# A change to a kernel

A Trainium2 kernel in raw Bass. Each change is traced through the code before it is run; then its result is given, and at the end why.

## The inputs

From the reference program:

~~~python
D_MODEL = 1024
BATCH = 1
SEQ = 256
DEPTH = 2
NSA_HEADS = 8
NSA_GROUPS = 2
NSA_HPG = NSA_HEADS // NSA_GROUPS
NSA_DK = 64
NSA_DV = 64
CMP_BLOCK = 32
CMP_STRIDE = 16
SLC_BLOCK = 64
N_SELECT = 16
WINDOW = 512
MLA_HEADS = 8
MLA_NOPE = 64
MLA_ROPE = 32
MLA_V = 64
MLA_Q_RANK = 384
MLA_KV_RANK = 256
ROPE_THETA = 10000.0
D_FF = 2816
N_MOD = 9
Q_BLOCK = 128
NORM_EPS = 1e-6
IN_SPLITS = (
    NSA_HEADS * NSA_DK,
    NSA_GROUPS * NSA_DK,
    NSA_GROUPS * NSA_DV,
    NSA_GROUPS * NSA_DK,
    NSA_GROUPS * NSA_DV,
    NSA_GROUPS * NSA_DK,
    NSA_GROUPS * NSA_DV,
    3 * NSA_HEADS,
    MLA_Q_RANK,
    MLA_KV_RANK,
    MLA_ROPE,
    2 * D_MODEL,
)
IN_TOTAL = sum(IN_SPLITS)
DEPTH_2 = 1
CONV_WIDTH = 512
CONV_K = 3
N_HEADS = 8
HEAD_DIM = 64
ATTN_WIDTH = N_HEADS * HEAD_DIM
N_GROUPS = 4
EXPERTS_PER_GROUP = 8
N_EXPERTS = N_GROUPS * EXPERTS_PER_GROUP
TOP_K_IN_GROUP = 2
D_EXPERT = 256
EPS = 1e-6
_drawn_inputs = setup_inputs
def setup_inputs(seed=0):
    out = dict(first_inputs(seed))
    for name, value in second_inputs(seed + 1).items():
        if name != "x":
            out[name + "_2"] = value
    return out
def setup_inputs(seed=0):
    import zlib
    import numpy as np
    out = dict(_drawn_inputs(seed))
    spreads = {}
    factors = {'cmpk_pe': 4.185,
     'mla_q_norm': 8.0,
     'mla_kv_norm': 8.0,
     'norm1_w_2': 5.949,
     'b_forget_2': 35.576,
     'q_norm_w_2': 56.18,
     'k_norm_w_2': 54.486,
     'norm2_w_2': 26.826,
     'b_router_group_2': 39.31,
     'b_router_expert_2': 52.04}
    for name, (base, spread) in spreads.items():
        noise = np.random.default_rng([zlib.crc32(name.encode()), seed]).standard_normal(out[name].shape)
        drawn = base * np.exp(spread * noise) if base else spread * noise
        out[name] = __import__('jax').numpy.asarray(drawn.astype(out[name].dtype))
    for name, factor in factors.items():
        out[name] = (out[name] * factor).astype(out[name].dtype)
    return out
~~~

## The kernel

This version passes the check below. Parts that the changes do not touch are left out, as marked.

~~~python
import numpy as np
from contextlib import ExitStack
import concourse.bass as bass
from concourse import mybir
F32 = mybir.dt.float32
F32R = mybir.dt.float32r
BF16 = mybir.dt.bfloat16
ALU = mybir.AluOpType
ACT = mybir.ActivationFunctionType
AX = mybir.AxisListType
P = 128
S = 256
T = S // P
D = 1024
KD = D // P
DEPTH = 2
HEADS = 8
DH = 64
GROUPS = 2
F_UNIT = 256
D_FF = 2816
FFN_UNITS = D_FF // F_UNIT
EXPERTS = 32
EXPERT_GROUPS = 4
PER_GROUP = EXPERTS // EXPERT_GROUPS
CMP_BLOCK, CMP_STRIDE = 32, 16
N_CMP = S // CMP_STRIDE - 1
Q_RANK, KV_RANK, ROPE, NOPE = 384, 256, 32, 64
QK = NOPE + ROPE
EPS = 1e-6
MASKED = -1e30
BLK = 2048
UNIT = 3 * BLK
MIX_IN_UNITS, MERGE_UNITS = 6, 3
LAYER_UNITS = 2 * FFN_UNITS + MIX_IN_UNITS + MERGE_UNITS
HYB_IN_UNITS = 7
HYB_U0 = DEPTH * LAYER_UNITS
MOE_U0 = HYB_U0 + HYB_IN_UNITS + MERGE_UNITS
ALL_UNITS = MOE_U0 + EXPERTS
ADA_COLS = 256
ADA_STEPS = 3 * D // ADA_COLS
# ... lines 42 to 51 left out
V_C, V_BADA, V_N1, V_N2, V_CONV, V_QN, V_KN, V_BF, V_BR = np.cumsum(
    [0, 16, STAGES * 24, 8, 8, 12, 1, 1, 8]).tolist()
V_ALL = V_BR + 36
# ... lines 55 to 58 left out
def program(nc, stream, ada, consts, vecs, layer_vecs, cmp_w1, fnorm, x_in, out):
    ctx = ExitStack()
    with ctx:
        def sb(name, shape, dt=F32):
            return ctx.enter_context(nc.sbuf_tensor(name, shape, dt))
        def sem(name):
            return ctx.enter_context(nc.semaphore(name))
# ... lines 66 to 69 left out
        uT_hi = sb("uT_hi", [P, KD, S], F32R)
        uT_lo = sb("uT_lo", [P, KD, S], F32R)
        gate_bc = sb("gate_bc", [P, D])
# ... lines 73 to 75 left out
        vec = sb("vec", [P, V_ALL])
        c_act = sb("c_act", [P, 16])
        lvec = sb("lvec", [P, L_ALL])
        modf = sb("modf", [P, 24])
# ... lines 80 to 83 left out
        arena = sb("arena", [P, 11520])
        def at(off, *shape, parts=P):
            n = int(np.prod(shape))
            v = arena[0:parts, off:off + n]
            if len(shape) == 2:
                return v.rearrange("p (a b) -> p a b", a=shape[0])
            if len(shape) == 3:
                return v.rearrange("p (a b c) -> p a b c", a=shape[0], b=shape[1])
            if len(shape) == 4:
                return v.rearrange("p (a b c d) -> p a b c d", a=shape[0], b=shape[1], c=shape[2])
            return v
        def rat(off, a, b):
            return r_arena[:, off:off + a * b].rearrange("p (a b) -> p a b", a=a)
        ident = cst[:, K_ID:K_ID + 128]
# ... lines 98 to 107 left out
        ss, ms, sq, rstd = stat[:, 0:2], stat[:, 2:4], stat[:, 4:6], stat[:, 6:8]
# ... lines 109 to 115 left out
        xn, uTf, diag = at(0, T, D), at(2048, KD, S), at(4096, KD, P)
# ... lines 117 to 139 left out
        gates_m = at(4096, T, 2 * D)
        y, ytmp = at(0, T, D), at(2048, T, 2, 512)
        cqT_hi, cqT_lo = rat(0, 5, S), rat(1280, 5, S)
        oT_hi = [rat(0, 4, S), rat(2048, 4, S)]
        oT_lo = [rat(1024, 4, S), rat(3072, 4, S)]
        yT_hi, yT_lo = rat(0, 8, S), rat(2048, 8, S)
        fn_bc = at(4096, D)
        xcb = at(0, T, 1536)
        qkv = at(4096, T, HYB_QKV)
        gates_h = at(7168, T, 2 * D)
        f_row = at(11264, T, 8)
        f_e, f_l, f_cum = at(11280, T, 8), at(11296, T, 8), at(11312, T, 8)
        nlogf = at(11328, T, 8)
# ... lines 153 to 172 left out
        ACC, GU, HT, MOD = bank[0:4], bank[4:6], bank[6], bank[7]
        landed = [sem(f"block_landed{j}") for j in range(3)]
        hi_ready = [sem(f"block_hi{j}") for j in range(3)]
        lo_ready = [sem(f"block_lo{j}") for j in range(3)]
        used = [sem(f"block_used{j}") for j in range(3)]
        x_landed, cst_landed, fn_landed = sem("x_landed"), sem("cst_landed"), sem("fn_landed")
        lvec_landed, out_landed = sem("lvec_landed"), sem("out_landed")
        ada_landed = [sem("ada_landed0"), sem("ada_landed1")]
        first_landed = [sem(f"first_landed{i}") for i in range(5)]
        c_ready, ada_chain, ada_ready = sem("c_ready"), sem("ada_chain"), sem("ada_ready")
        mod_step, mod_ready = sem("mod_step"), sem("mod_ready")
# ... lines 184 to 190 stand in the diff
        w_done, w_evac_a, w_evac_v = sem("w_done"), sem("w_evac_a"), sem("w_evac_v")
        lat_ss, lat_ms, lat_sq, lat_ready = sem("lat_ss"), sem("lat_ms"), sem("lat_sq"), sem("lat_ready")
        nsa_gate_ready = sem("nsa_gate_ready")
        cqT_psum, cqT_hi_done, cqT_ready = sem("cqT_psum"), sem("cqT_hi_done"), sem("cqT_ready")
        q_psum, ks_psum, kw_psum, c_psum = sem("q_psum"), sem("ks_psum"), sem("kw_psum"), sem("c_psum")
        q_ready, ks_ready, kw_ready, blocks_ready = sem("q_ready"), sem("ks_ready"), sem("kw_ready"), sem("blocks_ready")
        hidc_psum, hidc_ready, kvc_psum, kvc_ready = sem("hidc_psum"), sem("hidc_ready"), sem("kvc_psum"), sem("kvc_ready")
        uq_psum, uk_psum, uv_psum = sem("uq_psum"), sem("uk_psum"), sem("uv_psum")
        uq_copied, uk_copied, uv_ready, rope_done = sem("uq_copied"), sem("uk_copied"), sem("uv_ready"), sem("rope_done")
        qm_psum, km_psum, qm_ready, km_ready = sem("qm_psum"), sem("km_psum"), sem("qm_ready"), sem("km_ready")
        cs_psum, cs_ready, cp_exp, cp_psum, cp_ready, co_psum, co_done = (
            sem("cs_psum"), sem("cs_ready"), sem("cp_exp"), sem("cp_psum"), sem("cp_ready"), sem("co_psum"), sem("co_done"))
        sc_done, bias_done, nmax_done, exp_done = sem("sc_done"), sem("bias_done"), sem("nmax_done"), sem("exp_done")
        pt_psum, pt_copied_a, pt_copied_v, pv_done, o_done = (
            sem("pt_psum"), sem("pt_copied_a"), sem("pt_copied_v"), sem("pv_done"), sem("o_done"))
        oT_psum, oT_hi_done, oT_ready = sem("oT_psum"), sem("oT_hi_done"), sem("oT_ready")
        pa_psum, ya_done, pb_psum, y_ready = sem("pa_psum"), sem("ya_done"), sem("pb_psum"), sem("y_ready")
        yT_psum, yT_hi_done, yT_ready = sem("yT_psum"), sem("yT_hi_done"), sem("yT_ready")
        u_ready, uc_psum, uc_ready, b_psum, ya_f32, ya_hi_done = (
            sem("u_ready"), sem("uc_psum"), sem("uc_ready"), sem("b_psum"), sem("ya_f32"), sem("ya_hi_done"))
        f_exp, f_exp_in, f_ln, f_ln_in, logf_ready, fcum_psum, fcum_ready = (
            sem("f_exp"), sem("f_exp_in"), sem("f_ln"), sem("f_ln_in"), sem("logf_ready"), sem("fcum_psum"), sem("fcum_ready"))
        qkn_ms, qkn_sq, qkn_ready, kh_psum, kh_ready = (
            sem("qkn_ms"), sem("qkn_sq"), sem("qkn_ready"), sem("kh_psum"), sem("kh_ready"))
        r_psum, r_exp_in, r_exp, comb_ready = sem("r_psum"), sem("r_exp_in"), sem("r_exp"), sem("comb_ready")
        first_ready = sem("first_ready")
# ... lines 217 to 225 left out
        def _(sp):
            sp.dma_start(cst[:, :], consts).then_inc(cst_landed, 16)
            sp.dma_start(vec[:, :], vecs).then_inc(cst_landed, 16)
            for st in range(ADA_STEPS):
# ... lines 230 to 235 left out
                if st >= ADA_STEPS - 3:
                    j = st - (ADA_STEPS - 3)
                    sp.dma_start(raw[:, j * BLK:(j + 1) * BLK], stream[0, j]).then_inc(landed[j], 16)
            def load(u, j):
                sp.wait_ge(lo_ready[j], u)
                sp.dma_start(raw[:, j * BLK:(j + 1) * BLK], stream[u, j]).then_inc(landed[j], 16)
# ... lines 242 to 252 left out
        def _(pool):
# ... lines 254 to 256 left out
            def step(pair, slot, c0, ahead):
# ... lines 258 to 264 left out
                nc.gpsimd.tensor_tensor(w[:, 0:4], w[:, 0:4], w[:, 4:8], ALU.add).then_inc(ada_chain, 1)
                pool.wait_ge(ada_chain, done * 3 + 2)
                nc.gpsimd.tensor_tensor(w[:, 0:2], w[:, 0:2], w[:, 2:4], ALU.add).then_inc(ada_chain, 1)
                pool.wait_ge(ada_chain, done * 3 + 3)
                pool.wait_ge(mod_step, n + 1)
                nc.gpsimd.tensor_tensor(ada_sum[:, :], w[:, 0], w[:, 1], ALU.add).then_inc(ada_ready, 1)
# ... lines 271 to 273 left out
            pool.wait_ge(mod_step, ADA_STEPS + 1)
# ... lines 275 to 287 left out
        def _(act):
            def split(u, js):
                for j in js:
                    act.wait_ge(landed[j], 16 * u + 16)
                    act.wait_ge(used[j], u + 1)
                    act.activation(w_hi[:, j * BLK:(j + 1) * BLK], raw[:, j * BLK:(j + 1) * BLK],
                                   ACT.Copy).then_inc(hi_ready[j], 1)
            def rms_squares(q):
# ... lines 296 to 312 stand in the diff
                act.wait_ge(used[1], u + 2)
                act.activation(act_g[:, 1], GU[1][:, 0:F_UNIT], ACT.Silu).then_inc(silu_done, 1)
            def h_split(f):
                act.wait_ge(hT_psum, f + 1)
                act.activation(hT_hi[:, :, :], HT[:, :].rearrange("p (f s) -> p f s", f=2), ACT.Copy).then_inc(hT_hi_done, 1)
            def ffn(u0, f0, n, more):
                split(u0 + 1, (0,))
                silu(u0, f0)
                split(u0 + 1, (1,))
                split(u0, (2,))
                with act.Fori(1, n if more else n - 1) as i:
                    h_split(f0 + i - 1)
                    split(u0 + i + 1, (0,))
                    silu(u0 + i, f0 + i)
                    split(u0 + i + 1, (1,))
                    split(u0 + i, (2,))
                if not more:
                    h_split(f0 + n - 2)
                    silu(u0 + n - 1, f0 + n - 1)
                    split(u0 + n - 1, (2,))
                h_split(f0 + n - 1)
            def merge(u0, m, gates):
                split(u0, (2,))
                split(u0 + 1, (0,))
                split(u0 + 1, (1, 2))
                split(u0 + 2, (0,))
                for b in range(4):
                    act.wait_ge(yT_psum, 4 * m + b + 1)
                    act.activation(yT_hi[:, 2 * b:2 * b + 2], bank[4 + b if b < 3 else 0][:, :].rearrange("p (k s) -> p k s", k=2),
                                   ACT.Copy).then_inc(yT_hi_done, 1)
                split(u0 + 2, (1,))
                split(u0 + 2, (2,))
                split(u0 + 3, (0, 1))
# ... lines 346 to 354 left out
            def jobs_run(j0, jobs):
                job_exp(j0, jobs, 0)
                job_exp(j0, jobs, 1)
                for j, (kind, qt, g) in enumerate(jobs):
# ... lines 359 to 361 left out
                    act.activation(pT[j % 2][:, 0], bank[4][:, :].rearrange("p (h q) -> p h q", h=4), ACT.Copy).then_inc(pt_copied_a, 1)
# ... lines 363 to 365 left out
            act.activation(c_act[:, :], vec[:, V_C:V_C + 16], ACT.Silu).then_inc(c_ready, 1)
            for j in range(2):
                act.wait_ge(landed[j], 16)
                act.activation(w_hi[:, j * BLK:(j + 1) * BLK], raw[:, j * BLK:(j + 1) * BLK], ACT.Copy).then_inc(hi_ready[j], 1)
            with act.Fori(0, DEPTH) as l:
                u_mix = l * LAYER_UNITS + FFN_UNITS
# ... lines 372 to 380 left out
                act.activation(proj[:, 0, 0:512], bank[0][:, :], ACT.Copy).then_inc(w_evac_a, 1)
                act.activation(proj[:, :, 512:768], bank[2][:, :].rearrange("p (t c) -> p t c", t=T), ACT.Copy).then_inc(w_evac_a, 1)
# ... lines 383 to 389 left out
                act.activation(lsq, lms, ACT.Sqrt).then_inc(lat_sq, 1)
# ... lines 391 to 393 left out
                act.activation(proj[:, 0, 768:1280], bank[3][:, :], ACT.Copy).then_inc(w_evac_a, 1)
                act.activation(proj[:, :, 1280:1536], bank[5][:, :].rearrange("p (t c) -> p t c", t=T), ACT.Copy).then_inc(w_evac_a, 1)
# ... lines 396 to 398 left out
                act.activation(vsw[:, 0], bank[0][:, 184:440], ACT.Copy).then_inc(w_evac_a, 1)
                act.wait_ge(lvec_landed, l * 32 + 32)
                for b, cs in enumerate(((0, 1), (2, 3), (4,))):
                    act.wait_ge(cqT_psum, l * 3 + b + 1)
                    for i, c in enumerate(cs):
                        e = act.activation(cqT_hi[:, c], bank[2 + b][:, i * S:(i + 1) * S], ACT.Copy,
                                           scale=lvec[:, L_QN + c:L_QN + c + 1])
                    e.then_inc(cqT_hi_done, 1)
                for b in range(2):
                    act.wait_ge(q_psum, l * 2 + b + 1)
                    act.activation(qT[:, 2 * b:2 * b + 2], bank[5 + b][:, :].rearrange("p (c s) -> p c s", c=2), ACT.Copy,
                                   scale=DH ** -0.5).then_inc(q_ready, 1)
                act.wait_ge(ks_psum, l + 1)
                act.activation(kT[0][:, :, :], bank[0][:, :].rearrange("p (g s) -> p g s", g=2), ACT.Copy).then_inc(ks_ready, 1)
# ... lines 413 to 419 left out
                for b in range(4):
                    act.wait_ge(uq_psum, l * 4 + b + 1)
                    act.activation(q_tok[:, b // 2, 4 * (b % 2):4 * (b % 2) + 4].rearrange("p h c -> p (h c)"), bank[b][:, 0:384],
                                   ACT.Copy).then_inc(uq_copied, 1)
                for b in range(4):
                    act.wait_ge(qm_psum, l * 4 + b + 1)
                    act.activation(qkT_m[0:QK, 0, 2 * b:2 * b + 2], bank[b][0:QK, :].rearrange("p (h s) -> p h s", h=2),
                                   ACT.Copy).then_inc(qm_ready, 1)
# ... lines 428 to 430 left out
                act.activation(pT_cmp[:, :, :], bank[2][:, :].rearrange("p (a q) -> p a q", a=4), ACT.Copy).then_inc(cp_ready, 1)
# ... lines 432 to 435 left out
                act.activation(gates_m[:, 1, 0:512], bank[1][:, :], ACT.Sigmoid).then_inc(w_evac_a, 1)
                for m in (4, 5):
                    split(u_mix + m, (0, 1, 2))
                    b0, c0 = (3, 512) if m == 4 else (0, 1280)
# ... lines 440 to 445 left out
                for b in range(4):
                    act.wait_ge(oT_psum, l * 4 + b + 1)
                    act.activation(oT_hi[b // 2][:, 2 * (b % 2):2 * (b % 2) + 2], bank[3 + b][:, :].rearrange("p (c s) -> p c s", c=2),
                                   ACT.Copy).then_inc(oT_hi_done, 1)
# ... lines 450 to 452 left out
            q6, n6 = 3 * DEPTH, 3 * DEPTH
            act.wait_ge(x_ready, 2 * q6 + 2)
            act.dma_start(fn_bc, fnorm).then_inc(fn_landed, 16)
# ... lines 456 to 459 left out
            for m in range(HYB_IN_UNITS):
# ... lines 461 to 463 left out
                b0, n2 = 3 * (m % 2), 256 if m < 6 else 8
                if m < 4:
                    dst, c0 = (xcb, 768 * m) if m < 2 else (qkv, 768 * (m - 2))
                    act.activation(dst[:, 0, c0:c0 + 512], bank[b0][:, :], ACT.Copy).then_inc(w_evac_a, 1)
                    act.activation(dst[:, :, c0 + 512:c0 + 768], bank[b0 + 2][:, :].rearrange("p (t c) -> p t c", t=T),
                                   ACT.Copy).then_inc(w_evac_a, 1)
# ... lines 470 to 475 left out
                else:
# ... lines 477 to 479 left out
                    act.activation(gates_h[:, :, c0 + 512:c0 + 512 + n2],
                                   bank[b0 + 2][:, 0:2 * n2].rearrange("p (t c) -> p t c", t=T), ACT.Sigmoid).then_inc(w_evac_a, 1)
# ... lines 482 to 484 left out
            act.activation(qk_ss, qk_ss, ACT.Sqrt).then_inc(qkn_sq, 1)
# ... lines 486 to 489 left out
            for b in range(2):
                act.wait_ge(ya_f32, b + 1)
                act.activation(oT_hi[0][:, 2 * b:2 * b + 2], conv[:, 2 * b:2 * b + 2], ACT.Copy).then_inc(ya_hi_done, 1)
            for b in range(2):
                act.wait_ge(q_psum, DEPTH * 2 + b + 1)
                act.activation(qT_h[:, 2 * b:2 * b + 2], bank[b][:, :].rearrange("p (c s) -> p c s", c=2), ACT.Copy,
                               scale=qk_gain[:, 0:1]).then_inc(q_ready, 1)
            for b in range(2):
                act.wait_ge(kh_psum, b + 1)
                act.activation(kT_h[:, 2 * b:2 * b + 2], bank[2 + 2 * b][:, :].rearrange("p (c s) -> p c s", c=2), ACT.Copy,
                               scale=vec[:, V_KN:V_KN + 1]).then_inc(kh_ready, 1)
            jobs_run(DEPTH * NJ, HYB_JOBS)
            um = u + HYB_IN_UNITS
            split(um, (0, 1))
            for b in range(2):
                act.wait_ge(oT_psum, DEPTH * 4 + b + 1)
                act.activation(oT_hi[1][:, 2 * b:2 * b + 2], bank[5 + b][:, :].rearrange("p (c s) -> p c s", c=2),
                               ACT.Copy).then_inc(oT_hi_done, 1)
# ... lines 508 to 514 left out
        def _(dve):
            V = nc.vector
            links = [0, 0]
            def link(ins, layer=None):
                links[0] += 1
                ins.then_inc(chain, 1)
                dve.wait_ge(chain, links[1] + links[0])
            def split(u, js):
                for j in js:
# ... lines 524 to 555 stand in the diff
                                    ALU.subtract).then_inc(uT_ready, 1)
            def hidden(f, weight):
                for t in range(T):
                    dve.wait_ge(silu_done, f * 2 + t + 1)
                    up = GU[t][:, F_UNIT:2 * F_UNIT]
                    if weight is None:
# ... lines 562 to 569 left out
            def x_update(done):
                dve.wait_ge(*done)
                for t in range(T):
                    for h in range(2):
                        m = V.tensor_tensor(upd[:, t, h], ACC[2 * t + h][:, :], gate_bc[:, h * 512:(h + 1) * 512], ALU.mult)
# ... lines 575 to 581 stand in the diff
                split(u0, (2,))
                with dve.Fori(1, n if more else n - 1) as i:
                    h_split(f0 + i - 1)
                    split(u0 + i + 1, (0,))
                    hidden(f0 + i, i if moe else None)
                    split(u0 + i + 1, (1,))
                    split(u0 + i, (2,))
                if not more:
                    h_split(f0 + n - 2)
# ... lines 591 to 598 stand in the diff
                for t in range(T):
                    for h in range(2):
                        e = V.tensor_tensor(y[:, t, h * 512:(h + 1) * 512], gates[:, t, h * 512:(h + 1) * 512], ACC[2 * t + h][:, :], ALU.mult)
                e.then_inc(ya_done, 1)
                split(u0 + 1, (1, 2))
                split(u0 + 2, (0,))
                dve.wait_ge(pb_psum, m + 1)
                for t in range(T):
                    for h in range(2):
                        e = V.tensor_tensor(ytmp[:, t, h], gates[:, t, D + h * 512:D + (h + 1) * 512], ACC[2 * t + h][:, :], ALU.mult)
                    link(e)
                    yt = y[:, t].rearrange("p (h c) -> p h c", h=2)
                    V.tensor_tensor(yt, yt, ytmp[:, t], ALU.add).then_inc(y_ready, 1)
                for b in range(4):
                    dve.wait_ge(yT_hi_done, 4 * m + b + 1)
                    V.tensor_tensor(yT_lo[:, 2 * b:2 * b + 2], bank[4 + b if b < 3 else 0][:, :].rearrange("p (k s) -> p k s", k=2),
                                    f32(yT_hi[:, 2 * b:2 * b + 2]), ALU.subtract).then_inc(yT_ready, 1)
# ... lines 616 to 621 stand in the diff
                nk = (qt + 1) * P
                sc, sp = scores[j % 2], bank[0 + 2 * (j % 2):2 + 2 * (j % 2)]
                dve.wait_ge(sc_done, j0 + j + 1)
# ... lines 625 to 676 left out
            for j in range(2):
                b = slice(j * BLK, (j + 1) * BLK)
                dve.wait_ge(hi_ready[j], 1)
                V.tensor_tensor(w_lo[:, b], raw[:, b], f32(w_hi[:, b]), ALU.subtract).then_inc(lo_ready[j], 1)
            dve.wait_ge(x_landed, 16)
            dve.wait_ge(cst_landed, 32)
            V.memset(stat[:, 0:2], 0.0).then_inc(x_ready, 2)
# ... lines 684 to 691 stand in the diff
                dve.wait_ge(w_done, l * 6 + 1)
                V.tensor_copy(proj[:, 1, 0:512], bank[1][:, :]).then_inc(w_evac_v, 1)
                split(u_mix + 1, (2,))
                dve.wait_ge(lat_ss, l * 4 + 4)
                V.tensor_scalar(lms[:, 0:2], lss[:, 0:2], 1.0 / Q_RANK, EPS, ALU.mult, ALU.add)
                V.tensor_scalar(lms[:, 2:4], lss[:, 2:4], 1.0 / KV_RANK, EPS, ALU.mult, ALU.add).then_inc(lat_ms, 1)
# ... lines 698 to 724 left out
                for k in range(2):
                    tok = cT[:, k].rearrange("p (n j) -> p j n", j=CMP_STRIDE)
# ... lines 727 to 745 left out
                V.tensor_tensor(q_tok[:, :, :, NOPE + H2:QK], rope_b[:, :, :, 0:H2], rope_a[:, :, :, H2:ROPE], ALU.add).then_inc(rope_done, 1)
# ... lines 747 to 792 left out
                split(u_mix + 3, (1, 2))
                for m in (4, 5):
                    split(u_mix + m, (0, 1, 2))
                split(u_mix + 6, (0, 1))
                for b in range(4):
                    dve.wait_ge(oT_hi_done, l * 4 + b + 1)
# ... lines 799 to 818 stand in the diff
                if m + 1 < HYB_IN_UNITS:
                    split(u + m + 1, (0, 1))
                if m < 4:
# ... lines 822 to 837 left out
            V.tensor_scalar(qk_ss, qk_ss, 1.0 / DH, EPS, ALU.mult, ALU.add).then_inc(qkn_ms, 1)
# ... lines 839 to 851 left out
            V.tensor_scalar(f_l[:, :, :], f_e[:, :, :], 1.0, None, ALU.add).then_inc(f_ln_in, 1)
# ... lines 853 to 880 left out
            um = u + HYB_IN_UNITS
            split(um, (0, 1))
            for b in range(2):
                dve.wait_ge(oT_hi_done, DEPTH * 4 + b + 1)
# ... lines 885 to 892 stand in the diff
            lg = logits[:, :, 0:4]
            def ranks(v, n, gt, eq, tie, rank):
                for t in range(T):
# ... lines 896 to 922 left out
            V.reciprocal(p_sel, g_sum)
            link(V.reciprocal(e_sum, e_sum))
            link(V.tensor_tensor(e_sum, e_sum, p_sel, ALU.mult))
            link(V.tensor_tensor(e_w[:, :, :], e_exp[:, :, :], e_sum.unsqueeze(2).to_broadcast([P, T, 8]), ALU.mult))
            for t in range(T):
                e = V.tensor_tensor(comb[:, t].rearrange("p (g e) -> p g e", g=4), g_sel[:, t].unsqueeze(2).to_broadcast([P, 4, 8]),
# ... lines 929 to 935 stand in the diff
                pe.matmul(MOD[:, 64:65], zeros[:, 0:P], zeros[:, 0:1], start=True, stop=True, skip_group_check=True).then_inc(s_, 1)
            def carry_waits():
                pe.matmul(MOD[:, 64:65], zeros[:, 0:P], zeros[:, 0:1], start=True, stop=True, skip_group_check=True)
            def need(u, seen, off, n):
                for j in range(off // BLK, (off + n - 1) // BLK + 1):
# ... lines 941 to 943 left out
            def mm3(dst, xh, xl, off, n, first, last):
                pe.matmul(dst, xh, w_hi[:, off:off + n], start=first, stop=False, skip_group_check=True)
                pe.matmul(dst, xh, w_lo[:, off:off + n], start=False, stop=False, skip_group_check=True)
                return pe.matmul(dst, xl, w_hi[:, off:off + n], start=False, stop=last, skip_group_check=True)
            def tok(t):
                return slice(t * P, (t + 1) * P)
            def ada_step(n, col, first=None):
                if first is not None:
                    pe.wait_ge(mod_ready, first)
                pe.wait_ge(ada_ready, n - ADA_STEPS + 1)
                for h in range(2):
# ... lines 955 to 966 stand in the diff
                        if n2 > 0:
                            dst = bank[b0 + 2][:, t * n2:(t + 1) * n2]
                            m = mm3(dst, uT_hi[:, k, tok(t)], uT_lo[:, k, tok(t)], off + 512, n2, k == 0 and t == 0, k == KD - 1)
                    for j in close:
                        if k < KD - 1 and off < (j + 1) * BLK <= off + ncol:
                            m.then_inc(used[j], 1)
                    if ada_n is not None and k == 3:
# ... lines 974 to 1002 stand in the diff
                for t in range(T):
                    for c in range(2):
                        m = pe.transpose(HT[:, c * S + t * P:c * S + (t + 1) * P], hid[:, t, c * P:(c + 1) * P], ident)
                m.then_inc(hT_psum, 1)
            def down(u, f, last=False):
                pe.wait_ge(hT_ready, f + 1)
                pe.wait_ge(lo_ready[2], u + 1)
                for c in range(2):
                    for t in range(T):
                        for h in range(2):
                            m = mm3(ACC[2 * t + h][:, :], hT_hi[:, c, tok(t)], hT_lo[:, c, tok(t)], 2 * BLK + c * D + h * 512, 512,
# ... lines 1014 to 1022 stand in the diff
                for b in range(4):
                    pe.matmul(ACC[b][:, :], zeros[:, 0:P], zeros[:, :], start=True, stop=False, skip_group_check=True)
                with pe.Fori(1, n) as i:
                    turn(f0 + i - 1)
                    gate_up(u0 + i)
                    if stage is not None:
                        ada_step(stage * ADA_STEPS + i + 1, i * 2 + 2)
                    down(u0 + i - 1, f0 + i - 1)
                turn(f0 + n - 1)
                down(u0 + n - 1, f0 + n - 1, last=True)
# ... lines 1033 to 1044 left out
            def merge(u0, m, close2):
                u1, u2 = u0 + 1, u0 + 2
                half_product((oT_hi[0], oT_lo[0]), [(u0, k * D) for k in range(4)], {1: 0, 3: 1}, pa_psum, (oT_ready, 4 * m + 2))
                pe.wait_ge(oT_ready, 4 * m + 4)
                half_product((oT_hi[1], oT_lo[1]), [(u0, 4 * D), (u0, 5 * D), (u1, 0), (u1, D)], {1: 2, 3: 0}, pb_psum, (ya_done, m + 1))
                pe.wait_ge(y_ready, 2 * m + 2)
                for b in range(4):
                    if b == 3:
                        pe.wait_ge(y_ready, 2 * m + 2)
                    dst = bank[4 + b if b < 3 else 0]
                    for i in range(2):
                        for t in range(T):
                            e = pe.transpose(dst[:, i * S + t * P:i * S + (t + 1) * P], y[:, t, (2 * b + i) * P:(2 * b + i + 1) * P], ident)
                    e.then_inc(yT_psum, 1)
                for k in range(KD):
                    u, off = (u1, BLK + k * D) if k < 4 else (u2, (k - 4) * D)
                    if k % 2 == 0:
                        pe.wait_ge(lo_ready[off // BLK], u + 1)
                    if k == 0:
                        pe.wait_ge(yT_ready, 4 * m + 4)
                    for t in range(T):
                        for h in range(2):
                            e = mm3(ACC[2 * t + h][:, :], yT_hi[:, k, tok(t)], yT_lo[:, k, tok(t)], off + h * 512, 512, k == 0, k == KD - 1)
                    if k % 2 == 1:
                        e.then_inc(used[off // BLK], 1)
                    elif k == 6 and close2:
                        e.then_inc(used[2], 1)
            def sc_job(j0, jobs, j):
# ... lines 1073 to 1076 left out
                for p in range(2):
                    half = slice(DH * p, DH * p + DH)
# ... lines 1079 to 1138 left out
            for st in range(ADA_STEPS):
                slot = st % len(first_w)
                pe.wait_ge(first_landed[slot], 16 * (st // len(first_w)) + 16)
                for h in range(2):
                    for k in range(KD):
                        m = pe.matmul(MOD[:, 2 * st + h:2 * st + h + 1], first_w[slot][:, k, h * P:(h + 1) * P], c_act[:, k:k + 1],
                                      start=k == 0, stop=k == KD - 1, skip_group_check=True)
                m.then_inc(mod_step, 1)
            with pe.Fori(0, DEPTH) as l:
                j0_layer[0] = l
                u_mix = l * LAYER_UNITS + FFN_UNITS
# ... lines 1150 to 1160 stand in the diff
                src = lambda t, cols: proj[:, t, cols]
                pe.wait_ge(lat_ready, l + 1)
                pe.wait_ge(w_evac_a, l * 8 + 4)
                pe.wait_ge(w_evac_v, l * 3 + 2)
                for c in range(5):
                    m = turn_rows(bank[2 + c // 2][:, (c % 2) * S:(c % 2) * S + S], src, slice(C_CQ + c * P, C_CQ + c * P + P))
# ... lines 1167 to 1220 left out
                pe.wait_ge(lo_ready[0], u_mix + 4)
# ... lines 1222 to 1246 left out
                for p in range(2):
                    half = slice(DH * p, DH * p + DH)
# ... lines 1249 to 1277 left out
                for b in range(4):
                    o = o_a if b < 2 else o_b
                    for i in range(2):
                        c = 2 * (b % 2) + i
                        m = turn_rows(bank[3 + b][:, i * S:i * S + S], lambda t, c_: o[:, t, c_], slice(c * P, c * P + P))
                    m.then_inc(oT_psum, 1)
                pe.wait_ge(w_evac_a, l * 8 + 8)
                merge(u_mix + MIX_IN_UNITS, l, True)
                norm(l * 3 + 2)
# ... lines 1287 to 1301 stand in the diff
                m = turn_rows(bank[4 + c // 2][:, (c % 2) * S:(c % 2) * S + S], lambda t, c_: u_tok[:, t, c_], slice(c * P, c * P + P))
                if c % 2:
                    m.then_inc(uc_psum, 1)
# ... lines 1305 to 1329 left out
            um = u + HYB_IN_UNITS
# ... lines 1331 to 1338 left out
            pe.wait_ge(uT_ready, 4 * n6 + 8)
            pe.wait_ge(gate_ready, 2 * n6 + 4)
            pe.wait_ge(lo_ready[2], um + 3)
# ... lines 1342 to 1347 left out
def shape_constants():
# ... lines 1349 to 1365 left out
    half = ROPE // 2
# ... lines 1367 to 1375 left out
def kernel(**inputs):
# ... lines 1377 to 1382 left out
    at = [0]
# ... lines 1384 to 1399 left out
    for l in range(DEPTH):
# ... lines 1401 to 1403 left out
        q, kc, vc, ks, vs, kw, vw, gn, cq, ckv, kr, gm = np.split(a["w_in"][l], splits, axis=1)
# ... lines 1405 to 1465 left out
~~~

## The check

Each version is built for the chip and then run in the instruction-level simulator with its race detector on. The run must end, and the outputs must be finite and agree with the reference within bounds. A version can fail by a data race, a semaphore race, a deadlock, NaN or inf, wrong values, a read of memory that it has not written, or a refusal by the build. The simulator fills memory that was never written with NaN and refuses most reads of bytes that still belong to an earlier tile.

## Change 1, to the kernel above

~~~diff
--- before.py
+++ after.py
@@ -184,7 +184,8 @@
         x_ready, ss_done, ms_done, sq_done = sem("x_ready"), sem("ss_done"), sem("ms_done"), sem("sq_done")
         rstd_done, xn_done = sem("rstd_done"), sem("xn_done")
         diag_done, gate_psum, gate_ready = sem("diag_done"), sem("gate_psum"), sem("gate_ready")
-        uT_psum, uTf_done, uT_hi_done, uT_ready = sem("uT_psum"), sem("uTf_done"), sem("uT_hi_done"), sem("uT_ready")
+        uT_psum, uTf_done_a, uTf_done_v = sem("uT_psum"), sem("uTf_done_a"), sem("uTf_done_v")
+        uT_hi_done, uT_ready = sem("uT_hi_done"), sem("uT_ready")
         gu0_done, silu_done, h_done = sem("gu0_done"), sem("silu_done"), sem("h_done")
         hT_psum, hT_hi_done, hT_ready = sem("hT_psum"), sem("hT_hi_done"), sem("hT_ready")
         chain = sem("vector_chain")
@@ -296,17 +297,25 @@
                 for t in range(T):
                     act.wait_ge(x_ready, 2 * q + t + 1)
                     act.activation(xn[:, t], x[:, t], ACT.Square, accum_out=ss[:, t:t + 1]).then_inc(ss_done, 1)
-                act.wait_ge(ms_done, q + 1)
-                act.activation(sq, ms, ACT.Sqrt).then_inc(sq_done, 1)
+                    act.wait_ge(ms_done, 2 * q + t + 1)
+                    act.activation(sq[:, t:t + 1], ms[:, t:t + 1], ACT.Sqrt).then_inc(sq_done, 1)
             def norm(q, n):
                 rms_squares(q)
-                act.wait_ge(gate_psum, 2 * n + 1)
-                act.activation(gate_bc[:, 0:512], HT[:, :], ACT.Copy).then_inc(gate_ready, 1)
-                act.wait_ge(gate_psum, 2 * n + 2)
-                act.activation(gate_bc[:, 512:1024], GU[1][:, :], ACT.Copy).then_inc(gate_ready, 1)
+                act.wait_ge(mod_ready, n + 1)
                 for b in range(4):
-                    act.wait_ge(uTf_done, 4 * n + b + 1)
+                    if b % 2 == 0:
+                        act.wait_ge(uT_psum, 4 * n + b + 2)
+                        for k in (2 * b + 2, 2 * b + 3):
+                            e = act.activation(uTf[:, k], ACC[b + 1][:, (k % 2) * S:(k % 2) * S + S], ACT.Identity,
+                                               scale=modf[:, 8 + k:9 + k], bias=modf[:, k:k + 1])
+                        e.then_inc(uTf_done_a, 1)
+                        act.wait_ge(uTf_done_v, 2 * n + b // 2 + 1)
+                    else:
+                        act.wait_ge(uTf_done_a, 2 * n + b // 2 + 1)
                     act.activation(uT_hi[:, 2 * b:2 * b + 2], uTf[:, 2 * b:2 * b + 2], ACT.Copy).then_inc(uT_hi_done, 1)
+                for h, g in enumerate((HT, GU[1])):
+                    act.wait_ge(gate_psum, 2 * n + h + 1)
+                    act.activation(gate_bc[:, h * 512:(h + 1) * 512], g[:, :], ACT.Copy).then_inc(gate_ready, 1)
             def silu(u, f):
                 act.wait_ge(gu0_done, f + 1)
                 act.activation(act_g[:, 0], GU[0][:, 0:F_UNIT], ACT.Silu).then_inc(silu_done, 1)
@@ -524,32 +533,35 @@
                     b = slice(j * BLK, (j + 1) * BLK)
                     dve.wait_ge(hi_ready[j], u + 1)
                     V.tensor_tensor(w_lo[:, b], raw[:, b], f32(w_hi[:, b]), ALU.subtract).then_inc(lo_ready[j], 1)
-            def rms(q):
-                dve.wait_ge(ss_done, 2 * q + 2)
-                V.tensor_scalar(ms, ss, 1.0 / D, EPS, ALU.mult, ALU.add).then_inc(ms_done, 1)
-                dve.wait_ge(sq_done, q + 1)
-                V.reciprocal(rstd, sq).then_inc(rstd_done, 1)
-                dve.wait_ge(rstd_done, q + 1)
-            def norm(q, n, gain=None, half=1.0):
+            def rms(q, t):
+                c = slice(t, t + 1)
+                dve.wait_ge(ss_done, 2 * q + t + 1)
+                V.tensor_scalar(ms[:, c], ss[:, c], 1.0 / D, EPS, ALU.mult, ALU.add).then_inc(ms_done, 1)
+                dve.wait_ge(sq_done, 2 * q + t + 1)
+                V.reciprocal(rstd[:, c], sq[:, c]).then_inc(rstd_done, 1)
+                dve.wait_ge(rstd_done, 2 * q + t + 1)
+            def modulation(n, gain=None, half=1.0):
                 dve.wait_ge(mod_step, n * ADA_STEPS + ADA_STEPS + 1)
                 link(V.tensor_tensor(modf[:, :], MOD[:, 0:24], vec[:, bass.ds(V_BADA + n * 24, 24)], ALU.add))
-                V.tensor_scalar(modf[:, 8:16], modf[:, 8:16], 1.0, None, ALU.add).then_inc(mod_ready, 1)
+                e = V.tensor_scalar(modf[:, 8:16], modf[:, 8:16], 1.0, None, ALU.add)
+                if gain is not None:
+                    link(e)
+                    e = V.tensor_tensor(modf[:, 8:16], modf[:, 8:16], gain, ALU.mult)
+                e.then_inc(mod_ready, 1)
                 for k in range(KD):
                     d = V.tensor_scalar(diag[:, k], ident, modf[:, 16 + k:17 + k], half, ALU.mult, ALU.mult)
                 d.then_inc(diag_done, 1)
                 dve.wait_ge(mod_ready, n + 1)
-                if gain is not None:
-                    link(V.tensor_tensor(modf[:, 8:16], modf[:, 8:16], gain, ALU.mult))
-                rms(q)
-                for t in range(T):
+            def norm(q, n):
+                for t in range(T):
+                    rms(q, t)
                     V.tensor_scalar(xn[:, t], x[:, t], rstd[:, t:t + 1], None, ALU.mult).then_inc(xn_done, 1)
-                for b in range(4):
+                for b in (0, 2):
                     dve.wait_ge(uT_psum, 4 * n + b + 1)
-                    for i in range(2):
-                        k = 2 * b + i
-                        e = V.tensor_scalar(uTf[:, k], ACC[b][:, i * S:(i + 1) * S], modf[:, 8 + k:9 + k], modf[:, k:k + 1],
+                    for k in (2 * b, 2 * b + 1):
+                        e = V.tensor_scalar(uTf[:, k], ACC[b][:, (k % 2) * S:(k % 2) * S + S], modf[:, 8 + k:9 + k], modf[:, k:k + 1],
                                             ALU.mult, ALU.add)
-                    e.then_inc(uTf_done, 1)
+                    e.then_inc(uTf_done_v, 1)
                 for b in range(4):
                     dve.wait_ge(uT_hi_done, 4 * n + b + 1)
                     V.tensor_tensor(uT_lo[:, 2 * b:2 * b + 2], uTf[:, 2 * b:2 * b + 2], f32(uT_hi[:, 2 * b:2 * b + 2]),
@@ -575,7 +587,7 @@
                     link(m)
                     xt = x[:, t].rearrange("p (h c) -> p h c", h=2)
                     V.tensor_tensor(xt, xt, upd[:, t], ALU.add).then_inc(x_ready, 1)
-            def ffn(u0, f0, n, more, moe=False):
+            def ffn(u0, f0, n, more, following, moe=False):
                 split(u0 + 1, (0,))
                 hidden(f0, 0 if moe else None)
                 split(u0 + 1, (1,))
@@ -591,8 +603,9 @@
                     hidden(f0 + n - 1, n - 1)
                     split(u0 + n - 1, (2,))
                 h_split(f0 + n - 1)
+                following()
                 x_update((used[2], u0 + n + 1))
-            def merge(u0, m, gates):
+            def merge(u0, m, gates, following):
                 split(u0, (2,))
                 split(u0 + 1, (0,))
                 dve.wait_ge(pa_psum, m + 1)
@@ -616,6 +629,7 @@
                 split(u0 + 2, (1,))
                 split(u0 + 2, (2,))
                 split(u0 + 3, (0, 1))
+                following()
                 x_update((used[1], u0 + 4))
             def job_bias(j0, jobs, j):
                 kind, qt, g = jobs[j]
@@ -684,8 +698,9 @@
             with dve.Fori(0, DEPTH) as l:
                 links[:] = [0, l * CHAIN_PER_LAYER]
                 u_mix = l * LAYER_UNITS + FFN_UNITS
-                norm(l * 3, l * 3, half=0.5)
-                ffn(l * LAYER_UNITS, l * 2 * FFN_UNITS, FFN_UNITS, True)
+                modulation(l * 3, half=0.5)
+                norm(l * 3, l * 3)
+                ffn(l * LAYER_UNITS, l * 2 * FFN_UNITS, FFN_UNITS, True, lambda: modulation(l * 3 + 1))
                 norm(l * 3 + 1, l * 3 + 1)
                 split(u_mix, (2,))
                 split(u_mix + 1, (0, 1))
@@ -799,20 +814,22 @@
                     V.tensor_tensor(oT_lo[b // 2][:, 2 * (b % 2):2 * (b % 2) + 2], bank[3 + b][:, :].rearrange("p (c s) -> p c s", c=2),
                                     f32(oT_hi[b // 2][:, 2 * (b % 2):2 * (b % 2) + 2]), ALU.subtract).then_inc(oT_ready, 1)
                 dve.wait_ge(w_evac_a, l * 8 + 8)
-                merge(u_mix + MIX_IN_UNITS, l, gates_m)
-                norm(l * 3 + 2, l * 3 + 2, half=0.5)
-                ffn(l * LAYER_UNITS + FFN_UNITS + MIX_IN_UNITS + MERGE_UNITS, l * 2 * FFN_UNITS + FFN_UNITS, FFN_UNITS, True)
+                merge(u_mix + MIX_IN_UNITS, l, gates_m, lambda: modulation(l * 3 + 2, half=0.5))
+                norm(l * 3 + 2, l * 3 + 2)
+                ffn(l * LAYER_UNITS + FFN_UNITS + MIX_IN_UNITS + MERGE_UNITS, l * 2 * FFN_UNITS + FFN_UNITS, FFN_UNITS, True,
+                    lambda: None)
                 assert links[0] <= CHAIN_PER_LAYER
                 if links[0] < CHAIN_PER_LAYER:
                     V.memset(pad, 0.0).then_inc(chain, CHAIN_PER_LAYER - links[0])
             links[:] = [0, DEPTH * CHAIN_PER_LAYER]
             q6, n6 = 3 * DEPTH, 3 * DEPTH
-            rms(q6)
+            modulation(n6, gain=vec[:, V_N1:V_N1 + 8])
             dve.wait_ge(fn_landed, 16)
             for t in range(T):
+                rms(q6, t)
                 V.scalar_tensor_tensor(x[:, t], x[:, t], rstd[:, t:t + 1], fn_bc, ALU.mult, ALU.mult).then_inc(x_ready, 1)
             dve.wait_ge(x_ready, 2 * (q6 + 2))
-            norm(q6 + 1, n6, gain=vec[:, V_N1:V_N1 + 8])
+            norm(q6 + 1, n6)
             u = HYB_U0
             split(u, (2,))
             for m in range(HYB_IN_UNITS):
@@ -885,8 +902,8 @@
                 V.tensor_tensor(oT_lo[1][:, 2 * b:2 * b + 2], bank[5 + b][:, :].rearrange("p (c s) -> p c s", c=2),
                                 f32(oT_hi[1][:, 2 * b:2 * b + 2]), ALU.subtract).then_inc(oT_ready, 1)
             dve.wait_ge(w_evac_a, DEPTH * 8 + 11)
-            merge(um, DEPTH, gates_h)
-            norm(q6 + 2, n6 + 1, gain=vec[:, V_N2:V_N2 + 8])
+            merge(um, DEPTH, gates_h, lambda: modulation(n6 + 1, gain=vec[:, V_N2:V_N2 + 8]))
+            norm(q6 + 2, n6 + 1)
             dve.wait_ge(r_psum, 1)
             br = vec[:, V_BR:V_BR + 36].unsqueeze(1).to_broadcast([P, T, 36])
             link(V.tensor_tensor(logits[:, :, :], HT[:, 0:128].rearrange("p (t c) -> p t c", t=T)[:, :, 0:36], br, ALU.add))
@@ -929,7 +946,7 @@
                                     e_w[:, t].unsqueeze(1).to_broadcast([P, 4, 8]), ALU.mult)
             e.then_inc(comb_ready, 1)
             dve.wait_ge(comb_ready, 1)
-            ffn(MOE_U0, DEPTH * 2 * FFN_UNITS, EXPERTS, False, moe=True)
+            ffn(MOE_U0, DEPTH * 2 * FFN_UNITS, EXPERTS, False, lambda: None, moe=True)
         @block.tensor
         def _(pe):
             def release(s_):
@@ -955,12 +972,14 @@
                     m = pe.matmul(MOD[:, bass.ds(col + h, 1)], ada_sum[:, h * P:(h + 1) * P], ones[:, 0:1],
                                   start=True, stop=True, skip_group_check=True)
                 m.then_inc(mod_step, 1)
-            def columns(u, ncol, b0, ada_n=None, ada_c=0, stage=None, off0=0, ks=range(KD), close=(0, 1, 2)):
+            def columns(u, ncol, b0, ada_n=None, ada_c=0, stage=None, off0=0, close=(0, 1, 2), first_of=None):
                 seen, n2 = set(), ncol - 512
                 m = None
-                for k in ks:
+                for k in range(KD):
                     off = off0 + k * ncol
                     need(u, seen, off, ncol)
+                    if first_of is not None and k % 2 == 0:
+                        pe.wait_ge(uT_ready, 4 * first_of + k // 2 + 1)
                     for t in range(T):
                         m = mm3(bank[b0 + t][:, 0:min(512, ncol)], uT_hi[:, k, tok(t)], uT_lo[:, k, tok(t)], off, min(512, ncol),
                                 k == 0, k == KD - 1)
@@ -974,29 +993,34 @@
                         ada_step(ada_n, ada_c, stage)
                 m.then_inc(w_done, 1)
                 for j in close:
-                    if (j + 1) * BLK > off0 + (len(ks) - 1) * ncol:
+                    if (j + 1) * BLK > off0 + (KD - 1) * ncol:
                         release(used[j])
                 if ada_n is not None:
                     ada_step(ada_n + 1, ada_c + 2)
             def norm(n):
+                for t in range(T):
+                    pe.wait_ge(xn_done, 2 * n + t + 1)
+                    for b in range(4):
+                        for k in (2 * b, 2 * b + 1):
+                            m = pe.transpose(ACC[b][:, (k % 2) * S + t * P:(k % 2) * S + (t + 1) * P], xn[:, t, k * P:(k + 1) * P], ident)
+                        if t == T - 1:
+                            m.then_inc(uT_psum, 1)
                 pe.wait_ge(diag_done, n + 1)
                 for h, b in enumerate((HT, GU[1])):
                     pe.matmul(b[:, :], ones, diag[:, 4 * h:4 * h + 4], start=True, stop=True).then_inc(gate_psum, 1)
-                pe.wait_ge(xn_done, 2 * n + 2)
-                for b in range(4):
-                    for i in range(2):
-                        for t in range(T):
-                            m = pe.transpose(ACC[b][:, i * S + t * P:i * S + (t + 1) * P], xn[:, t, (2 * b + i) * P:(2 * b + i + 1) * P], ident)
-                    m.then_inc(uT_psum, 1)
-            def gate_up(u):
+            def gate_up(u, first_of=None):
                 seen = set()
-                for k in range(KD):
+                order = [(k, t) for k in range(KD) for t in range(T)] if first_of is None else [(k, t) for t in range(T) for k in range(KD)]
+                for k, t in order:
                     need(u, seen, k * 512, 512)
-                    for t in range(T):
-                        m = mm3(GU[t][:, :], uT_hi[:, k, tok(t)], uT_lo[:, k, tok(t)], k * 512, 512, k == 0, k == KD - 1)
-                        if k == KD - 1 and t == 0:
-                            m.then_inc(gu0_done, 1)
-                    if k in (3, 7):
+                    if first_of is not None and t == 0 and k % 2 == 0:
+                        pe.wait_ge(uT_ready, 4 * first_of + k // 2 + 1)
+                    if first_of is not None and t == 1 and k == 0:
+                        pe.wait_ge(gate_ready, 2 * first_of + 2)
+                    m = mm3(GU[t][:, :], uT_hi[:, k, tok(t)], uT_lo[:, k, tok(t)], k * 512, 512, k == 0, k == KD - 1)
+                    if k == KD - 1 and t == 0:
+                        m.then_inc(gu0_done, 1)
+                    if t == T - 1 and k in (3, 7):
                         m.then_inc(used[k // 4], 1)
             def turn(f):
                 pe.wait_ge(h_done, f * 2 + 2)
@@ -1014,9 +1038,7 @@
                                     False, last and c == 1)
                 m.then_inc(used[2], 1)
             def ffn(u0, f0, n, nn, stage):
-                pe.wait_ge(uT_ready, 4 * nn + 4)
-                pe.wait_ge(gate_ready, 2 * nn + 2)
-                gate_up(u0)
+                gate_up(u0, nn)
                 if stage is not None:
                     ada_step(stage * ADA_STEPS, 0, stage)
                     ada_step(stage * ADA_STEPS + 1, 2)
@@ -1150,11 +1172,12 @@
                 norm(l * 3)
                 ffn(l * LAYER_UNITS, l * 2 * FFN_UNITS, FFN_UNITS, l * 3, l * 3 + 1)
                 norm(l * 3 + 1)
-                pe.wait_ge(uT_ready, l * 12 + 8)
-                pe.wait_ge(gate_ready, l * 6 + 4)
                 stage = l * 3 + 2
                 for m in range(2):
-                    columns(u_mix + m, 768, 3 * m, stage * ADA_STEPS + 2 * m, 4 * m, stage if m == 0 else None)
+                    if m == 1:
+                        pe.wait_ge(gate_ready, l * 6 + 4)
+                    columns(u_mix + m, 768, 3 * m, stage * ADA_STEPS + 2 * m, 4 * m, stage if m == 0 else None,
+                            first_of=l * 3 + 1 if m == 0 else None)
                 pe.wait_ge(w_evac_a, l * 8 + 2)
                 pe.wait_ge(w_evac_v, l * 3 + 1)
                 columns(u_mix + 2, U2_COLS, 0, stage * ADA_STEPS + 4, 8, close=(0,))
@@ -1287,15 +1310,15 @@
                 ffn(l * LAYER_UNITS + FFN_UNITS + MIX_IN_UNITS + MERGE_UNITS, l * 2 * FFN_UNITS + FFN_UNITS, FFN_UNITS, l * 3 + 2, l * 3 + 3)
             n6, u = 3 * DEPTH, HYB_U0
             norm(n6)
-            pe.wait_ge(uT_ready, 4 * n6 + 4)
-            pe.wait_ge(gate_ready, 2 * n6 + 2)
             evac_a = [2, 4, 6, 8, 9, 10, 11]
             for m in range(HYB_IN_UNITS):
+                if m == 1:
+                    pe.wait_ge(gate_ready, 2 * n6 + 2)
                 if m >= 2:
                     pe.wait_ge(w_evac_a, DEPTH * 8 + evac_a[m - 2])
                     pe.wait_ge(w_evac_v, DEPTH * 3 + min(m - 1, 4))
                 columns(u + m, 768 if m < 6 else 520, 3 * (m % 2), (n6 + 1) * ADA_STEPS + 2 * m if m < 6 else None, 4 * m,
-                        n6 + 1 if m == 0 else None)
+                        n6 + 1 if m == 0 else None, first_of=n6 if m == 0 else None)
             pe.wait_ge(w_evac_a, DEPTH * 8 + 11)
             pe.wait_ge(u_ready, 1)
             for c in range(4):
~~~

### Trace

1. Hunks in order.
- Semaphores: `uTf_done` becomes `uTf_done_a` and `uTf_done_v`.
- ACT norm: the square root runs per `t`. ACT evacuates `ACC[1]` and `ACC[3]` through `Identity` with `modf`. The `gate_bc` copies move to the end.
- DVE: `rms(q, t)` runs per column. The modulation part (MOD read, `modf`, `diag`) becomes `modulation`, with the gain folded in before `mod_ready`. `norm` evacuates banks 0 and 2 only.
- DVE `ffn`/`merge`: `following()` runs before `x_update`.
- DVE layer loop and tail: calls to `modulation`. At the tail, `modulation(n6, ...)` stands before `dve.wait_ge(fn_landed, 16)`.
- PE: `columns` and `gate_up` gain `first_of`. `norm` transposes per `t` first, then does the `diag` matmuls. The waits for `gate_ready` move later.

2. Semaphore counts for the root mean square. `x_ready` starts at 2 from the memset, so for q=0 ACT waits 1 and then 2. `ss_done`, `ms_done`, `sq_done` and `rstd_done` each gain 2 per q, with waits 2q+1 and 2q+2. For q=0, t=0: Square gives `ss_done` 1, DVE `ms_done` 1, ACT `sq_done` 1, DVE `rstd_done` 1, `xn_done` 1. ACT then does t=1. Each engine waits only for the other's preceding item, so no cycle forms. Square of t=1 writes `xn[:, 1]`, while DVE and PE use `xn[:, 0]`; the slices are disjoint.

3. Do two engines share an ACC bank in `norm`? At t=1 PE finishes bank b and then increments `uT_psum`. DVE waits 4n+1 for bank 0 and 4n+3 for bank 2. ACT waits 4n+2 for bank 1 and 4n+4 for bank 3. PE has moved to a later bank each time, and the Trainium skill (TensorE) states that matmuls complete in program order. Banks stay separate.

4. `uTf` handoff, n=0. For b=0 ACT writes k=2,3 from bank 1 (`uTf_done_a` 1), waits `uTf_done_v` 1, and splits k=0,1. For b=1 it waits `uTf_done_a` 1. For b=2 it writes k=6,7 (`uTf_done_a` 2), waits `uTf_done_v` 2; for b=3 it waits `uTf_done_a` 2. DVE issues both of its evacuations before any `uT_hi_done` wait, so there is no deadlock. ACT reads `modf` after `act.wait_ge(mod_ready, n + 1)`, and with gain that increment now sits on the gain multiply, linked behind the +1. The `Identity` operands, a PSUM input with [P,1] scale and bias, are legal for ScalarE.

5. Early start of the consumers. `gate_up(u0, nn)` at t=0 writes bank 4 with k pairs gated by `uT_ready` 4nn+1..4nn+4. At t=1 it writes bank 5 after `gate_ready` 2nn+2, the copy out of `GU[1]`. HT is written by `turn` later still. `columns` for m=0 writes banks 0, 1, 2: the first `uT_ready` follows DVE's reads of banks 0 and 2, and follows `uT_hi_done` 4n+1, which ACT issues after its bank 1 read. ACT's queue is strict FIFO. m=1 uses banks 3 to 5 and waits `gate_ready`. `used[k // 4]` is still raised once, at t=1 for k=3 and 7.

6. Is MOD read while PE writes bank 7? In the first `ffn` of a layer, i=1..10 issue steps 2..11, so `mod_step` reaches its bound before the last `turn`. Only `down` remains, writing banks 0 to 3. In `merge`, `split(u0 + 3, (0, 1))` follows ACT's `used[1]` at u0+4, the k=7 matmul. PE then waits for `xn_done`, which DVE raises later. That closes this suspicion on the printed lines.

7. Does `diag`, now written before `x_update`, meet `upd`? `diag` is `at(4096, KD, P)`, arena columns 4096 to 5119. `upd` is defined in a left-out line, so this stays open. `gates_m` at 4096 was last read by DVE before the `y_ready` increments, on which PE's yT path and then `used[1]` depend; that is ordered.

8. Tail: does anything else own columns 4096 to 5119? Printed: `fn_bc = at(4096, D)`, D=1024, hence columns 4096 to 5119, exactly the columns of `diag`. ACT fills it:
`act.wait_ge(x_ready, 2 * q6 + 2)` then `act.dma_start(fn_bc, fnorm).then_inc(fn_landed, 16)`.
With q6=6 the bound is 14. `x_ready` is 2 plus two for each of six updates, which is 14 as soon as the second layer's last `x_update` ends. The DMA may fly from there.

9. DVE from the same point. The old order was `rms(q6)`, wait `fn_landed` 16, read `fn_bc` twice, wait `x_ready`, then `norm` writes `diag`: DMA write, read, overwrite, all ordered. The new order is `modulation(n6, gain=...)`: wait `mod_step`, write `modf`, link, link, gain, then eight
`V.tensor_scalar(diag[:, k], ident, modf[:, 16 + k:17 + k], half, ...)`
and only afterwards `dve.wait_ge(fn_landed, 16)`. What could order the eight writes against the DMA? `mod_step` comes from PE ada steps in the previous `ffn` and says nothing about `fn_landed`. `chain` and `mod_ready` are DVE's own. ACT's wait on `x_ready` 14 precedes `modulation`, so it does not hold the DMA behind the `diag` writes. No edge exists either way.

10. Consequence. If the DMA lands last, `fn_bc` is right for the scaling, but PE's gate matmuls in `norm(n6)` read `fnorm` rows as `diag`. If DVE writes last, x is multiplied by the diagonal matrix. `diag` is never rewritten before `norm(n6)` reads it. Every schedule is wrong, and the two writes are an unordered overlap for the race detector.

11. Remaining: `modulation(n6 + 1)` in the last merge has the `gates_h` region at 7168 up, clear of `diag`. Link counts per layer stay: `modulation` keeps one link without gain, as `norm` had.

12. Weighing: the counts, banks and handoffs close. The one certain fault is the DMA into `fn_bc` against DVE's `diag` writes on the same 1024 columns. The detector should report it when the two writes meet, before the wrong values reach the output. An overlap of `upd` with `diag` would come earlier but cannot be read from the printed lines. The forecast is a data race.

Verdict before the run: it fails with a data race (chance of passing: 4 in 100).

### Result

The version failed with a data race.

~~~text
RaceCondition: Single-core race (core 0)
WRITE(arena) without proper synchronization with prior op WRITE(arena) that updates fn_landed to 16, but this WRITE only waited on fn_landed >= 0. The prior op is SDMA packets on HWDGE queue of Activation (qActDynamicHW) engines 0,1,2,3,4,5,6,7,8,9,10,11,12,13,14,15 (#4 on engine 0).
Prior Instruction I-963 : ACT DMACopy wait:S[x_ready]>=14 out=[dt.float32@arena_set+4096:[[11520, 128], [1, 1024]]] in=[dt.float32@final_norm_rows_set:[[1024, 128], [1, 1024]]] queue=qActDynamicHW mode=Copy oob_is_err=True cce_op=AluOpType.bypass single_packet=False ant_dge_precooked=True  update:S[fn_landed]+=16
Current Instruction I-2215 : DVE TensorScalarPtr out=[dt.float32@arena_set+4096:[[11520, 128], [1, 128]]] in=[dt.float32@cst_set:[[1746, 128], [1, 128]], dt.float32@modf_set+16:[[24, 128], [1, 1]], 1] op0=AluOpType.mult reverse0=False op1=AluOpType.mult reverse1=False apply_transpose=False is_tensor_scalar_addr=False is_scalar_tensor_tensor=False is_tensor_tensor_scan=False negate_second_output=False 
~~~

## Trying a fix

Step 9 found this fault. I-963 is ACT's DMA into `fn_bc` (offset 4096, 1024 columns), which raises `fn_landed` to 16; I-2215 is DVE's 128-column `diag` write, which waited on `fn_landed` >= 0. `modulation(n6, ...)` must follow both the landing and the reads of `fn_bc`.

~~~diff
--- before.py
+++ after.py
@@ -824,5 +824,4 @@
             links[:] = [0, DEPTH * CHAIN_PER_LAYER]
             q6, n6 = 3 * DEPTH, 3 * DEPTH
-            modulation(n6, gain=vec[:, V_N1:V_N1 + 8])
             dve.wait_ge(fn_landed, 16)
             for t in range(T):
@@ -830,4 +829,5 @@
                 V.scalar_tensor_tensor(x[:, t], x[:, t], rstd[:, t:t + 1], fn_bc, ALU.mult, ALU.mult).then_inc(x_ready, 1)
             dve.wait_ge(x_ready, 2 * (q6 + 2))
+            modulation(n6, gain=vec[:, V_N1:V_N1 + 8])
             norm(q6 + 1, n6)
             u = HYB_U0
~~~

The eight `diag` writes now follow `fn_landed` 16 and `x_ready` 16, hence the DMA and both reads of `fn_bc`. The link count is unchanged, and `norm(n6)` on ACT and PE still waits for `mod_ready` and `diag_done`. Neither `rms(q6, t)` nor the scaling needs the modulation, so no cycle forms. The remaining risk is a fault further on, in the hybrid tail or the last merge, where left-out lines may use bank 7 or columns 4096 to 5119. Chance of passing: 77 in 100.

The patched version passed the check.

The pass confirms that this order leaves no race that the check reports; the patched version was not run on a chip. The patch cures the fault: all eight `diag` writes now come after the DMA has landed and both reads of `fn_bc` are done. It gives up the early `modulation` at this one place, ahead of the final scaling, and keeps the rest of the change. Giving `fn_bc` columns apart from `diag` would be another place to mend.

## Why change 1 failed

The deciding rule comes from the message and from the Trainium skill on DMA: landing is known only at the full increment of the completion semaphore. Before the change, DVE wrote `diag` in `norm(q6 + 1, ...)`, after `dve.wait_ge(fn_landed, 16)`, both reads of `fn_bc` and the wait for `x_ready`; that order protected the shared columns.

A chip would be harmed: `diag` holds rows of `fnorm` for the gate matmuls, or `x` is scaled by `diag` rows, or each happens in part (not run).

The trace in hindsight. The forecast was right. Steps 8 and 9 decided it, and both hold. Step 7 rested on a left-out line, the place of `upd`; the patched version keeps `modulation` before `x_update` inside the layers and in the last merge and passes, so the check finds no fault there. The same pass, in the simulator only, bears out the bank, semaphore and early-start closures of steps 2 to 6. Step 10's wrong values were reasoned, not run, because the detector stopped the run first.

To carry over. When a write to a reused scratch region is hoisted above a semaphore wait, list every view that overlaps its bytes and check whether that wait was what kept a DMA's or another engine's access to one of them apart from the write.
